# A change to a kernel

A Trainium2 kernel in Tile. Each change is traced through the code before it is run; then its result is given, and at the end why.

## The inputs

From the reference program:

~~~python
D_MODEL = 1024
BATCH = 1
SEQ = 256
DEPTH = 2
GRID_W = 64
Q_BLOCK = 128
HEAD_DIM = 64
ROPE_THETA = 10000.0
RMS_EPS = 1e-6
LN_EPS = 1e-5
A_HEADS = 4
A_KV_HEADS = 2
B_HEADS = 4
NA_WIN_H = 8
NA_WIN_W = 16
C_HEADS = 4
C_NOPE = 64
C_ROPE = 32
C_V = 64
C_Q_RANK = 192
C_KV_RANK = 128
D_CH = 256
CONV_W = 31
N_BRANCH = 4
MIX_W = 256
D_FF = 2816
N_EXPERTS = 8
TOP_K = 2
D_FF_EXPERT = 3584
ALPHA = (2 * DEPTH) ** 0.25
BETA = (8 * DEPTH) ** -0.25
D_IN = ((A_HEADS + 2 * A_KV_HEADS) * HEAD_DIM + 3 * B_HEADS * HEAD_DIM
        + C_Q_RANK + C_KV_RANK + C_ROPE + 2 * D_CH + N_BRANCH * D_MODEL)
kernel_name = 'hybrid_gated_encoder_block'
~~~

The reference program's inputs, by name, type and shape:

~~~text
x: float32 [1, 256, 1024]
ln_in_g: float32 [1024]
ln_in_b: float32 [1024]
w_in: float32 [2, 1024, 6240]
a_q_norm: float32 [2, 64]
a_k_norm: float32 [2, 64]
b_rpb: float32 [2, 4, 15, 31]
c_q_norm: float32 [2, 192]
c_kv_norm: float32 [2, 128]
c_w_uq: float32 [2, 192, 384]
c_w_ukv: float32 [2, 128, 512]
d_conv_w: float32 [2, 31, 1, 256]
d_conv_b: float32 [2, 256]
d_ln_g: float32 [2, 256]
d_ln_b: float32 [2, 256]
w_branch: float32 [2, 4, 256, 1024]
w_out: float32 [2, 1024, 1024]
ln_mix_g: float32 [2, 1024]
ln_mix_b: float32 [2, 1024]
ffn_w1: float32 [1, 1024, 2816]
ffn_w3: float32 [1, 1024, 2816]
ffn_w2: float32 [1, 2816, 1024]
moe_router: float32 [1, 1024, 8]
moe_w1: float32 [1, 8, 1024, 3584]
moe_w3: float32 [1, 8, 1024, 3584]
moe_w2: float32 [1, 8, 3584, 1024]
ln_ffn_g: float32 [2, 1024]
ln_ffn_b: float32 [2, 1024]
~~~

## The kernel

This version passes the check below.

~~~python
import math
from contextlib import ExitStack, nullcontext
import numpy as np
import concourse.bass as bass
import concourse.tile as tile
from concourse import mybir
from concourse.bass import ds
from concourse.masks import make_identity
F32 = mybir.dt.float32
F32R = mybir.dt.float32r
BF16 = mybir.dt.bfloat16
I32 = mybir.dt.int32
U32 = mybir.dt.uint32
AF = mybir.ActivationFunctionType
ALU = mybir.AluOpType
AX = mybir.AxisListType
PSUM = bass.MemoryType.PSUM
D = 1024
S = 256
DEPTH = 2
GRID_W = 64
FF = 2816
NE = 8
FFE = 3584
NU = 42
ALPHA = (2 * DEPTH) ** 0.25
LN_EPS = 1e-5
RMS_EPS = 1e-6
CONV = 31
PAD = CONV // 2
CAP = 128
NZ = 5
LAG = 2
AHEAD = 3
SM_G, SM_CQ, SM_CKV, SM_CW, SM_CB, SM_LG, SM_LB, SM_N = 0, 384, 386, 387, 449, 451, 453, 455
K_CA, K_SA, K_CC, K_SC, K_IO, K_N = 0, 128, 256, 320, 384, 512
def _units():
    seq = []
    for l in range(DEPTH):
        for c, n in (("A", 2048), ("Bqk", 2048)):
            seq += [((c, l, u), n) for u in range(2)]
        seq.append((("Bv", l, 0), 2048))
        seq += [(("C", l, u), 1408) for u in range(2)]
        seq += [(("glu", l, u), 2048) for u in range(2)]
        for n in range(4):
            seq += [(("gate", l, n, h, u), 2048) for h in range(2) for u in range(2)]
            seq.append((("branch", l, n), 2048))
        seq += [(("out", l, h, u), 2048) for h in range(2) for u in range(2)]
        if l == 0:
            seq += [(("f1", j, u), 2048) for j in range(FF // 256) for u in range(2)]
            seq += [(("f2", j), 2048) for j in range(FF // 256)]
    place, off = {}, 0
    for k, n in seq:
        place[k] = (off, n)
        off += 128 * n
    return place, off
PLACE, PRE = _units()
def trunk(tc, A, out):
    nc = tc.nc
    ctx = ExitStack()
    pool = lambda name, **kw: ctx.enter_context(tc.tile_pool(name=name, **kw))
    cst = pool("cst", bufs=1)
    rawp = pool("raw", bufs=4)
    wp = pool("w", bufs=3)
    xp = pool("x", bufs=2)
    lnp = pool("ln", bufs=1)
    zp = pool("z", bufs=1)
    small = pool("small", bufs=2)
    mm = pool("mm", bufs=4, space=PSUM)
    sps = pool("sps", bufs=2, space=PSUM)
    trp = pool("trp", bufs=2, space=PSUM)
    def f(ap):
        return ap.bitcast(F32)
    def load_gb(i):
        g = lnp.tile([128, 2 * D], F32, name="gb")
        nc.sync.dma_start(g[0:1], A["lnp"][i:i + 1])
        for c in (slice(0, D), slice(D, 2 * D)):
            nc.gpsimd.partition_broadcast(g[:, c], g[0:1, c])
        g = g.rearrange("p (a d) -> p a d", a=2)
        return g
    x_in = xp.tile([128, 2, D], F32, name="x")
    gb0 = load_gb(0)
    for t in range(2):
        nc.sync.dma_start(x_in[:, t], A["x"][t * 128:(t + 1) * 128, :])
    kc = cst.tile([128, K_N], F32, name="kc")
    ident = cst.tile([128, 128], F32, name="ident")
    make_identity(nc, ident)
    xh = cst.tile([128, 2, 8, 128], F32R, name="xh")
    xl = cst.tile([128, 2, 8, 128], F32R, name="xl")
    nhalf = cst.tile([128, 16], F32, name="nhalf")
    nc.vector.memset(nhalf, -0.5)
    def fetch(src, pool=None, tag="raw", bufs=None, n=2048, parts=1):
        raw = (pool or rawp).tile([128, 2048], F32, name="raw", tag=tag, **({"bufs": bufs} if bufs else {}))
        for i in range(parts):
            c = slice(i * n // parts, (i + 1) * n // parts)
            nc.sync.dma_start(raw[:, c], src[:, c])
        return raw
    def split(raw, n=2048, parts=2, eng=None):
        wh = wp.tile([128, 2048], F32R, name="wh")
        wl = wp.tile([128, 2048], F32R, name="wl")
        for i in range(parts):
            c = slice(i * n // parts, (i + 1) * n // parts)
            hilo(wh[:, c], wl[:, c], raw[:, c], eng)
        return wh, wl
    later, ahead = [], []
    def unit(*key):
        for _ in range(5):
            if later:
                later.pop(0)()
        if ahead:
            ahead.pop(0)()
        off, n = PLACE[key]
        src = A["wpre"]
        return split(fetch(bass.AP(tensor=src.tensor, offset=src.offset + off, ap=[[n, 128], [1, n]]), n=n), n)
    def hilo(hi, lo, src, eng=None):
        nc.scalar.activation(hi, src, AF.Copy)
        (eng or nc.vector).tensor_tensor(lo, src, f(hi), op=ALU.subtract)
    def mm3(ps, ops, start, stop):
        n = len(ops)
        for q, (i, j) in enumerate(((0, 2), (0, 3), (1, 2))):
            for k, o in enumerate(ops):
                nc.tensor.matmul(ps, o[i], o[j], start=start and q == 0 and k == 0, stop=stop and q == 2 and k == n - 1)
    def rsqrt(out, var, scale, eps):
        n = out.shape[-1]
        if scale is None:
            nc.vector.tensor_scalar(out, var, eps, None, op0=ALU.add)
        else:
            nc.vector.tensor_scalar(out, var, scale, eps, op0=ALU.mult, op1=ALU.add)
        nc.gpsimd.tensor_tensor(out, out, nhalf[:, :n], op=ALU.pow)
    def stats(xn):
        st = small.tile([128, 2, 6], F32, name="st")
        for h in range(2):
            nc.vector.bn_stats(st[:, h], xn[:, h * 512:(h + 1) * 512])
        mv = small.tile([128, 2], F32, name="mv")
        nc.vector.bn_aggr(mv, st.rearrange("p a b -> p (a b)"))
        rs = small.tile([128, 1], F32, name="rs")
        rsqrt(rs, mv[:, 1:2], None, LN_EPS)
        return mv[:, 0:1], rs
    def scaled(xn, gb, mean, rs):
        for h in range(2):
            c = slice(h * 512, (h + 1) * 512)
            nc.vector.scalar_tensor_tensor(xn[:, c], xn[:, c], mean, gb[:, 0, c],
                                           op0=ALU.subtract, op1=ALU.mult)
            nc.vector.scalar_tensor_tensor(xn[:, c], xn[:, c], rs, gb[:, 1, c],
                                           op0=ALU.mult, op1=ALU.add)
    def norm(xn, gb):
        scaled(xn, gb, *stats(xn))
    def norm_sums(xn, gb, sums):
        nm = small.tile([128, 2], F32, name="nmean")
        nc.vector.tensor_scalar(nm[:, 0:1], sums[:, 0:1], sums[:, 1:2], -1.0 / D, op0=ALU.add, op1=ALU.mult)
        nc.vector.tensor_scalar(nm[:, 1:2], nm[:, 0:1], 1.0 / 32, None, op0=ALU.mult)
        vs = small.tile([128, 2], F32, name="vs")
        rs = small.tile([128, 1], F32, name="rs")
        half = [slice(h * 512, (h + 1) * 512) for h in range(2)]
        for h in range(2):
            sq = sps.tile([128, 512], F32, name="s")
            nc.scalar.activation(sq, xn[:, half[h]], AF.Square, scale=1.0 / 32, bias=nm[:, 1:2],
                                 accum_out=vs[:, h:h + 1])
        for h in range(2):
            nc.vector.scalar_tensor_tensor(xn[:, half[h]], xn[:, half[h]], nm[:, 0:1], gb[:, 0, half[h]],
                                           op0=ALU.add, op1=ALU.mult)
        nc.vector.tensor_scalar(rs, vs[:, 0:1], vs[:, 1:2], LN_EPS, op0=ALU.add, op1=ALU.add)
        nc.gpsimd.tensor_tensor(rs, rs, nhalf[:, 0:1], op=ALU.pow)
        for h in range(2):
            nc.vector.scalar_tensor_tensor(xn[:, half[h]], xn[:, half[h]], rs, gb[:, 1, half[h]],
                                           op0=ALU.mult, op1=ALU.add)
            yield half[h]
    xn_t = [None]
    def residual_norm(t, x, ps, gb):
        if t == 0:
            xn_t[0] = xp.tile([128, 2, D], F32, name="x")
        xn = xn_t[0][:, t]
        for h in range(2):
            c = slice(h * 512, (h + 1) * 512)
            nc.vector.scalar_tensor_tensor(xn[:, c], x[:, c], ALPHA, ps[h], op0=ALU.mult, op1=ALU.add)
        norm(xn, gb)
        return xn
    def transposed(t, src):
        for j in range(2):
            ps = trp.tile([128, 4, 128], F32, name="tr")
            for i in range(4):
                k = 4 * j + i
                nc.tensor.transpose(ps[:, i], src[:, k * 128:(k + 1) * 128], ident)
            hilo(xh[:, t, 4 * j:4 * j + 4], xl[:, t, 4 * j:4 * j + 4], ps)
    def gemm_tok(keys, n, by_tile=False):
        ps = [mm.tile([128, 512], F32, name="mm") for _ in range(2)]
        per = 8 // len(keys)
        todo = []
        for u, key in enumerate(keys):
            w = unit(*key)
            todo += [(t, u, w) for t in range(2)]
            if not by_tile:
                part(todo, ps, per, n)
                todo = []
        part(sorted(todo, key=lambda a: a[0]), ps, per, n)
        return ps
    def part(todo, ps, per, n):
        for t, u, (wh, wl) in todo:
            ops = []
            for i in range(per):
                k = u * per + i
                w = slice(i * n, (i + 1) * n)
                ops.append((xh[:, t, k], xl[:, t, k], wh[:, w], wl[:, w]))
            mm3(ps[t][:, :n], ops, u == 0, (u + 1) * per == 8)
    def gemm_feat(keys):
        ps = [mm.tile([128, 2, 128], F32, name="mm") for _ in range(4)]
        for u, key in enumerate(keys):
            wh, wl = unit(*key)
            for b in range(4):
                ops = []
                for i in range(4):
                    k = u * 4 + i
                    w = slice(i * 512 + b * 128, i * 512 + (b + 1) * 128)
                    ops.append((wh[:, w], wl[:, w], xh[:, :, k], xl[:, :, k]))
                mm3(ps[b], ops, u == 0, u == 1)
        return [p.rearrange("p t c -> p (t c)") for p in ps]
    def rope(dst, src, tmp, cos, sin, n):
        h = n // 2
        heads = src.shape[1]
        b = [128, heads, n]
        nc.vector.tensor_tensor(tmp, src, cos[:, None, :].to_broadcast(b), op=ALU.mult)
        bh = [128, heads, h]
        nc.vector.tensor_tensor(dst[:, :, 0:h], src[:, :, h:n], sin[:, None, 0:h].to_broadcast(bh), op=ALU.mult)
        nc.vector.tensor_tensor(dst[:, :, h:n], src[:, :, 0:h], sin[:, None, h:n].to_broadcast(bh), op=ALU.mult)
        nc.vector.tensor_tensor(dst, dst, tmp, op=ALU.add)
    def blocks(*shapes):
        key = f"z{len(zs) % NZ}"
        z, off, out = zp.tile([128, 2048], F32, name="z", tag=key), 0, []
        zs.append(z)
        for p, a, n in shapes:
            out.append(z[:p, off:off + a * n].rearrange("p (a n) -> p a n", a=a))
            off += a * n
        return out
    zs = []
    def attend(pp, heads, qk, v, scale, bias, yh, yl):
        for h in heads:
            q, k = qk(h)
            sc = sps.tile([128, 2, S], F32, name="s")
            for t in range(2):
                nc.tensor.matmul(sc[:, t], q[:, t * 128:(t + 1) * 128], k, start=True, stop=True)
            m = scale
            p, pt = pp[h % 2]
            if bias is not None:
                nc.vector.scalar_tensor_tensor(p, sc, scale, bias(h), op0=ALU.mult, op1=ALU.add)
                sc, m = p, 1.0
            mx = small.tile([128, 2], F32, name="mx")
            nc.vector.tensor_reduce(mx, sc, axis=AX.X, op=ALU.max)
            nm = small.tile([128, 2], F32, name="nm")
            nc.vector.tensor_scalar(nm, mx, -m, None, op0=ALU.mult)
            sm = small.tile([128, 2], F32, name="sm")
            for t in range(2):
                nc.scalar.activation(p[:, t], sc[:, t], AF.Exp, scale=m, bias=nm[:, t:t + 1],
                                     accum_out=sm[:, t:t + 1])
            rc = small.tile([128, 2], F32, name="rc")
            nc.vector.reciprocal(rc, sm)
            for t in range(2):
                nc.vector.tensor_scalar(p[:, t], p[:, t], rc[:, t:t + 1], None, op0=ALU.mult)
            ptp = trp.tile([128, 2, S], F32, name="tr")
            for t in range(2):
                for kt in range(2):
                    nc.tensor.transpose(ptp[:, kt, t * 128:(t + 1) * 128], p[:, t, kt * 128:(kt + 1) * 128], ident)
            nc.scalar.activation(pt, ptp, AF.Copy)
            b = (h % 2) * 64
            yp = trp.tile([128, S], F32, name="tr")
            for kt in range(2):
                nc.tensor.matmul(yp[b:b + 64], v(h, kt), pt[:, kt], start=kt == 0, stop=kt == 1)
            hilo(yh[b:b + 64, h // 2], yl[b:b + 64, h // 2], yp[b:b + 64])
    def mixer(l, xs, gb):
        x = []
        with tc.tile_pool(name=f"mix{l}", bufs=1, reuse_waits="tile") as mp:
            with tc.manual_schedule() if l == 0 else nullcontext():
                pa = [mm.tile([128, 512], F32, name="mm") for _ in range(2)]
                wA = []
                for t in range(2):
                    x.append(xs(t))
                    wA.append(unit("A", l, t))
                    transposed(t, x[t])
                    part([(t, 0, wA[0])], pa, 4, 512)
                part([(0, 1, wA[1]), (1, 1, wA[1])], pa, 4, 512)
            if l == 0:
                nc.sync.dma_start(kc, A["kc"])
            two = (128, 2, S)
            qkA, vA, qkB = blocks((128, 3, S), (128, 2, 128), (128, 4, S))
            vB, p0, p1, pt0 = blocks(two, two, two, two)
            cw, cT = blocks((128, 1, 1280), (128, 3, S))
            cw = cw[:, 0]
            qC, kC = blocks((96, 4, S), (96, 4, S))
            vC, bb, pt1, sq = blocks(two, two, two, (128, 1, 384))
            sq = sq[:, 0]
            pp = ((p0, pt0), (p1, pt1))
            sm = mp.tile([128, SM_N], F32, name="smc")
            nc.sync.dma_start(sm, A["sm"][l])
            gt = gb()
            yT = lambda: (mp.tile([128, 2, S], F32R, name="yh", bufs=3),
                          mp.tile([128, 2, S], F32R, name="yl", bufs=3))
            for t in range(2):
                nc.scalar.activation(sq, pa[t][:, 0:384], AF.Square)
                nc.scalar.activation(vA[:, t], pa[t][:, 384:512], AF.Copy)
                ms = small.tile([128, 6], F32, name="ms")
                nc.vector.tensor_reduce(ms, sq.rearrange("p (h d) -> p h d", d=64), axis=AX.X, op=ALU.add)
                rsqrt(ms, ms, 1.0 / 64, RMS_EPS)
                xg = mp.tile([128, 384], F32, name="tk", bufs=2)
                nc.vector.tensor_tensor(xg, pa[t][:, 0:384], sm[:, SM_G:SM_G + 384], op=ALU.mult)
                xg = xg.rearrange("p (h d) -> p h d", d=64)
                tmp = sq.rearrange("p (h d) -> p h d", d=64)
                qk = mp.tile([128, 384], F32, name="tk", bufs=2)
                qk3 = qk.rearrange("p (h d) -> p h d", d=64)
                rope(qk3, xg, tmp, kc[:, K_CA + t * 64:K_CA + (t + 1) * 64],
                     kc[:, K_SA + t * 64:K_SA + (t + 1) * 64], 64)
                nc.vector.tensor_tensor(qk3, qk3, ms[:, :, None].to_broadcast([128, 6, 64]), op=ALU.mult)
                ps = trp.tile([128, 3, 128], F32, name="tr")
                for i in range(3):
                    nc.tensor.transpose(ps[:, i], qk[:, i * 128:(i + 1) * 128], ident)
                nc.scalar.activation(qkA[:, :, t * 128:(t + 1) * 128], ps, AF.Copy)
            pb = gemm_feat([("Bqk", l, 0), ("Bqk", l, 1)])
            for b in range(4):
                nc.scalar.activation(qkB[:, b], pb[b], AF.Copy)
            pv = gemm_tok([("Bv", l, 0)], 256)
            for t in range(2):
                nc.scalar.activation(vB[:, t], pv[t][:, :S], AF.Copy)
            yA = yT()
            lo64 = lambda h: slice((h // 2) * 64, (h // 2) * 64 + 64)
            attend(pp, range(4), lambda h: (qkA[lo64(h), h % 2], qkA[lo64(h), 2]),
                   lambda h, kt: vA[:, kt, lo64(h)], 0.125, None, *yA)
            nc.sync.dma_start(cw, A["cw"][l])
            pc = gemm_tok([("C", l, 0), ("C", l, 1)], 352)
            ca = mp.tile([128, 2, 352], F32, name="ca", tag="ca")
            for t in range(2):
                nc.scalar.activation(ca[:, t], pc[t][:, :352], AF.Copy)
                rc = small.tile([128, 2], F32, name="rcc")
                nc.vector.scalar_tensor_tensor(sq[:, 0:192], ca[:, t, 0:192], 1.0 / 192, ca[:, t, 0:192],
                                               op0=ALU.mult, op1=ALU.mult, accum_out=rc[:, 0:1])
                nc.vector.scalar_tensor_tensor(sq[:, 192:320], ca[:, t, 192:320], 1.0 / 128, ca[:, t, 192:320],
                                               op0=ALU.mult, op1=ALU.mult, accum_out=rc[:, 1:2])
                rsqrt(rc, rc, None, RMS_EPS)
                nc.vector.tensor_scalar(ca[:, t, 0:192], ca[:, t, 0:192], rc[:, 0:1], None, op0=ALU.mult)
                nc.vector.tensor_scalar(ca[:, t, 192:320], ca[:, t, 192:320], rc[:, 1:2], None, op0=ALU.mult)
                ps = trp.tile([128, 3, 128], F32, name="tr")
                nc.tensor.transpose(ps[:, 0], ca[:, t, 0:128], ident)
                nc.tensor.transpose(ps[0:64, 1], ca[:, t, 128:192], ident)
                nc.tensor.transpose(ps[:, 2], ca[:, t, 192:320], ident)
                tt = slice(t * 128, (t + 1) * 128)
                nc.vector.tensor_scalar(cT[:, 0, tt], ps[:, 0], sm[:, SM_CQ:SM_CQ + 1], None, op0=ALU.mult)
                nc.vector.tensor_scalar(cT[0:64, 1, tt], ps[0:64, 1], sm[0:64, SM_CQ + 1:SM_CQ + 2], None, op0=ALU.mult)
                nc.vector.tensor_scalar(cT[:, 2, tt], ps[:, 2], sm[:, SM_CKV:SM_CKV + 1], None, op0=ALU.mult)
            for t in range(2):
                tt = slice(t * 128, (t + 1) * 128)
                cos = kc[:, K_CC + t * 32:K_CC + (t + 1) * 32]
                sin = kc[:, K_SC + t * 32:K_SC + (t + 1) * 32]
                pq = mm.tile([128, 512], F32, name="mm")
                nc.tensor.matmul(pq[:, :384], cT[:, 0, tt], cw[:, 0:384], start=True, stop=False)
                nc.tensor.matmul(pq[:, :384], cT[0:64, 1, tt], cw[0:64, 384:768], start=False, stop=True)
                pk = mm.tile([128, 512], F32, name="mm")
                nc.tensor.matmul(pk, cT[:, 2, tt], cw[:, 768:1280], start=True, stop=True)
                qf = mp.tile([128, 384], F32, name="tk", bufs=2)
                qf3 = qf.rearrange("p (h d) -> p h d", d=96)
                nc.scalar.activation(qf, pq[:, :384], AF.Copy)
                tmp = sq
                t3 = tmp[:, 0:128].rearrange("p (h d) -> p h d", d=32)
                u3 = tmp[:, 128:256].rearrange("p (h d) -> p h d", d=32)
                rope(u3, qf3[:, :, 64:96], t3, cos, sin, 32)
                nc.vector.tensor_copy(qf3[:, :, 64:96], u3)
                kf = mp.tile([128, 384], F32, name="tk", bufs=2)
                kf3 = kf.rearrange("p (h d) -> p h d", d=96)
                nc.scalar.activation(kf3[:, :, 0:64], pk[:, 0:256].rearrange("p (h d) -> p h d", d=64), AF.Copy)
                nc.scalar.activation(vC[:, t], pk[:, 256:512], AF.Copy)
                k1 = tmp[:, 256:288].rearrange("p (h d) -> p h d", d=32)
                k2 = tmp[:, 288:320].rearrange("p (h d) -> p h d", d=32)
                rope(k2, ca[:, t, 320:352].rearrange("p (h d) -> p h d", d=32), k1, cos, sin, 32)
                nc.vector.tensor_copy(kf3[:, :, 64:96], k2.to_broadcast([128, 4, 32]))
                for dst, src in ((qC, qf), (kC, kf)):
                    ps = trp.tile([128, 4, 128], F32, name="tr")
                    for h in range(4):
                        nc.tensor.transpose(ps[0:96, h], src[:, h * 96:(h + 1) * 96], ident)
                    nc.scalar.activation(dst[:, :, tt], ps[0:96], AF.Copy)
            bt = {}
            def bias(h):
                nc.sync.dma_start(bb, A["biasB"][l, h])
                return bb
            yB = yT()
            hb = lambda h: slice((h % 2) * 64, (h % 2) * 64 + 64)
            attend(pp, range(4), lambda h: (qkB[hb(h), h // 2], qkB[hb(h), 2 + h // 2]),
                   lambda h, kt: vB[:, kt, h * 64:(h + 1) * 64], 0.125, bias, *yB)
            pg = gemm_feat([("glu", l, 0), ("glu", l, 1)])
            ud = mp.tile([128, 2, S + 2 * PAD], F32, name="ud")
            nc.vector.memset(ud, 0.0)
            for c in range(2):
                sg = mp.tile([128, S], F32, name="sg", bufs=2)
                nc.scalar.activation(sg, pg[2 + c], AF.Sigmoid)
                nc.vector.tensor_tensor(ud[:, c, PAD:PAD + S], pg[c], sg, op=ALU.mult)
            ac = mp.tile([128, 2, S], F32, name="ac", tag="ca")
            for c in range(2):
                w = lambda k, c=c: sm[:, SM_CW + c * CONV + k:SM_CW + c * CONV + k + 1]
                later.append(lambda c=c, w=w: nc.vector.tensor_scalar(
                    ac[:, c], ud[:, c, 0:S], w(0), sm[:, SM_CB + c:SM_CB + c + 1], op0=ALU.mult, op1=ALU.add))
                for k in range(1, CONV):
                    later.append(lambda c=c, k=k, w=w: nc.vector.scalar_tensor_tensor(
                        ac[:, c], ud[:, c, k:k + S], w(k), ac[:, c], op0=ALU.mult, op1=ALU.add))
            yC = yD = None
            merged = mp.tile([128, 2, D], F32, name="merged")
            for n in range(4):
                if n == 3:
                    while later:
                        later.pop(0)()
                    yD = yT()
                    dn = mp.tile([128, 2, S], F32, name="dn", tag="ud")
                    for t in range(2):
                        ps = trp.tile([128, S], F32, name="tr")
                        for c in range(2):
                            nc.tensor.transpose(ps[:, c * 128:(c + 1) * 128], ac[:, c, t * 128:(t + 1) * 128], ident)
                        st = small.tile([128, 2, 6], F32, name="st")
                        nc.vector.bn_stats(st[:, 0], ps)
                        mv = small.tile([128, 2], F32, name="mv")
                        nc.vector.bn_aggr(mv, st[:, 0])
                        rs = small.tile([128, 1], F32, name="rs")
                        rsqrt(rs, mv[:, 1:2], None, LN_EPS)
                        nc.vector.tensor_scalar(dn[:, t], ps, mv[:, 0:1], rs, op0=ALU.subtract, op1=ALU.mult)
                    for c in range(2):
                        ps = trp.tile([128, S], F32, name="tr")
                        for t in range(2):
                            nc.tensor.transpose(ps[:, t * 128:(t + 1) * 128], dn[:, t, c * 128:(c + 1) * 128], ident)
                        yd = mp.tile([128, S], F32, name="sg", bufs=2)
                        nc.scalar.activation(yd, ps, AF.Silu, scale=sm[:, SM_LG + c:SM_LG + c + 1],
                                             bias=sm[:, SM_LB + c:SM_LB + c + 1])
                        hilo(yD[0][:, c], yD[1][:, c], yd)
                gate = []
                for h in range(2):
                    pg = gemm_tok([("gate", l, n, h, 0), ("gate", l, n, h, 1)], 512)
                    g = mp.tile([128, 2, 512], F32, name="gate", bufs=3)
                    for t in range(2):
                        nc.scalar.activation(g[:, t], pg[t], AF.Copy)
                    nc.scalar.activation(g, g, AF.Sigmoid)
                    gate.append(g)
                if n == 1:
                    yC = yT()
                    attend(pp, range(4), lambda h: (qC[:, h], kC[:, h]),
                           lambda h, kt: vC[:, kt, h * 64:(h + 1) * 64], 96 ** -0.5, None, *yC)
                    if l == DEPTH - 1:
                        ahead.extend(lambda n=n: moe_raw.append(moe_fetch(n)) for n in range(NZ))
                yh, yl = (yA, yB, yC, yD)[n]
                wh, wl = unit("branch", l, n)
                for t in range(2):
                    for h in range(2):
                        ps = mm.tile([128, 512], F32, name="mm")
                        ops = []
                        for k in range(2):
                            w = slice(k * D + h * 512, k * D + (h + 1) * 512)
                            tt = slice(t * 128, (t + 1) * 128)
                            ops.append((yh[:, k, tt], yl[:, k, tt], wh[:, w], wl[:, w]))
                        mm3(ps, ops, True, True)
                        c = slice(h * 512, (h + 1) * 512)
                        if n == 0:
                            nc.vector.tensor_tensor(merged[:, t, c], ps, gate[h][:, t], op=ALU.mult)
                        else:
                            nc.vector.tensor_tensor(gate[h][:, t], ps, gate[h][:, t], op=ALU.mult)
                            nc.vector.tensor_tensor(merged[:, t, c], merged[:, t, c], gate[h][:, t], op=ALU.add)
                    if n == 3:
                        transposed(t, merged[:, t])
            po = [gemm_tok([("out", l, h, 0), ("out", l, h, 1)], 512, by_tile=h == 1) for h in range(2)]
            return lambda t: residual_norm(t, x[t], [po[0][t], po[1][t]], gt)
    def swiglu(fp, ps):
        s = fp.tile([128, 256], F32, name="fs", bufs=2)
        nc.scalar.activation(s, ps[:, 0:256], AF.Silu)
        nc.vector.tensor_tensor(s, ps[:, 256:512], s, op=ALU.mult)
        return s
    def ffn(xs, gb):
        with tc.tile_pool(name="ffn", bufs=1, reuse_waits="tile") as fp:
            x = []
            for t in range(2):
                x.append(xs(t))
                transposed(t, x[t])
            gt = gb()
            nj = FF // 256
            hh, hl = [], []
            z, = blocks((128, 4, 512))
            for _ in range(NZ - 1):
                zs.append(None)
            for j in range(nj):
                ps = gemm_tok([("f1", j, 0), ("f1", j, 1)], 512)
                tr = trp.tile([128, 2, S], F32, name="tr")
                for t in range(2):
                    s = swiglu(fp, ps[t])
                    for i in range(2):
                        nc.tensor.transpose(tr[:, i, t * 128:(t + 1) * 128], s[:, i * 128:(i + 1) * 128], ident)
                if j < 2:
                    a, b = (z[:, i].bitcast(F32R).rearrange("p (t s) -> p t s", t=2) for i in (2 * j, 2 * j + 1))
                else:
                    a = fp.tile([128, 2, S], F32R, name="hh", bufs=nj - 2)
                    b = fp.tile([128, 2, S], F32R, name="hl", bufs=nj - 2)
                hilo(a, b, tr)
                hh.append(a)
                hl.append(b)
            po = [[mm.tile([128, 512], F32, name="mm") for _ in range(2)] for _ in range(2)]
            def second(j, t, wh, wl):
                tt = slice(t * 128, (t + 1) * 128)
                for h in range(2):
                    ops = []
                    for k in range(2):
                        w = slice(k * D + h * 512, k * D + (h + 1) * 512)
                        ops.append((hh[j][:, k, tt], hl[j][:, k, tt], wh[:, w], wl[:, w]))
                    mm3(po[t][h], ops, j == 0, j == nj - 1)
            for j in range(nj - 2):
                w = unit("f2", j)
                for t in range(2):
                    second(j, t, *w)
            ws = [(j, unit("f2", j)) for j in (nj - 2, nj - 1)]
            for t in range(2):
                for j, w in ws:
                    second(j, t, *w)
            return lambda t: residual_norm(t, x[t], po[t], gt)
    order = []
    for j in range(FFE // 256 + LAG):
        order += [2 * j, 2 * j + 1] * (j < FFE // 256) + [28 + j - LAG] * (j >= LAG)
    moe_raw = []
    def moe_fetch(n):
        return fetch(A["wmoe"][0, order[n]], zp, f"z{n}")
    def moe(xs, gb):
        with tc.tile_pool(name="moe", bufs=1, reuse_waits="tile") as ep:
            nj = FFE // 256
            src = A["wmoe"]
            ready = {}
            count = [0]
            places = [(zp, f"z{n}", None) for n in range(NZ)] + [(rawp, "raw", None)] * 4 + [(ep, "raw2", None)]
            places += [(lnp, "gb", None), (xp, "x", None)]
            ring = len(places)
            def prefetch(i, p, tag, n):
                ready[0, order[i]] = fetch(src[0, order[i]], p, tag, n)
            def block(e, i, inner):
                last = e == NE - 1 and i in order[-2:]
                if inner:
                    raw = fetch(src[e, i], *places[count[0] % NZ])
                    count[0] += 1
                elif (e, i) in ready:
                    raw = ready.pop((e, i))
                else:
                    while places[count[0] % ring][1] == "gb" and (e * NU + order.index(i)) > NE * NU - 36:
                        count[0] += 1
                    raw = fetch(src[e, i], *places[count[0] % ring], parts=2 if last else 1)
                    count[0] += 1
                return split(raw, parts=2 if e == NE - 1 and i in order[-8:] else 1)
            for n in range(NZ, ring - 2):
                prefetch(n, *places[n])
            for n in range(NZ):
                ready[0, order[n]] = moe_raw[n]
            count[0] = ring - 2
            first_parts = []
            def first_split():
                first_parts.append(split(ready.pop((0, order[len(first_parts)])), eng=nc.gpsimd))
            iota = kc[:, K_IO:K_IO + 128]
            rt = ep.tile([128, 8, NE], F32, name="rt")
            nc.sync.dma_start(rt, A["router"])
            tri = ep.tile([128, 2, 128], BF16, name="tri")
            nc.vector.memset(tri, 1.0)
            nc.gpsimd.affine_select(tri[:, 0], tri[:, 0], pattern=[[1, 128]], compare_op=ALU.is_gt, fill=0.0,
                                    base=0, channel_multiplier=-1)
            xT = ep.tile([128, 2, 8, 128], F32, name="rxT", tag="xe")
            sh = [128, 2, NE]
            pos = ep.tile(sh, F32, name="pos")
            selb = ep.tile(sh, BF16, name="selb")
            top = ep.tile(sh, F32, name="top")
            idx = ep.tile([128, 2, 8], U32, name="idx")
            oh2 = ep.tile([128, 2, 2, NE], F32, name="oh2")
            pp = sps.tile([128, 2, NE], F32, name="s")
            x, lps, sel = [], [], []
            flat = lambda a, t: a[:, t].rearrange("p k c -> p (k c)")
            def logits(t, copies):
                lps.append(sps.tile([NE, 128], F32, name="s"))
                for j in range(2):
                    ps = trp.tile([128, 4, 128], F32, name="tr")
                    for i in range(4):
                        k = 4 * j + i
                        nc.tensor.transpose(ps[:, i], x[t][:, k * 128:(k + 1) * 128], ident)
                    copies[j](xT[:, t, 4 * j:4 * j + 4], ps)
                for j in range(2):
                    for k in range(4 * j, 4 * j + 4):
                        nc.tensor.matmul(lps[t], rt[:, k], xT[:, t, k], start=k == 0, stop=k == 7)
            def by_token(t):
                lgT = ep.tile([NE, 128], F32, name="lgT", tag="fs", bufs=2)
                nc.scalar.activation(lgT, lps[t], AF.Copy)
                lp = trp.tile([128, NE], F32, name="tr")
                nc.tensor.transpose(lp, lgT, ident[0:NE, 0:NE])
                lg = ep.tile([128, NE], F32, name="lg", bufs=2)
                nc.scalar.activation(lg, lp, AF.Copy)
                return lg
            def two(t, lg):
                nc.vector.max(top[:, t], lg)
                nc.vector.max_index(idx[:, t], top[:, t], lg)
                sel.append(ep.tile([128, NE], F32, name="sel", bufs=2))
                nc.vector.tensor_tensor(oh2[:, t], iota[:, None, 0:NE].to_broadcast([128, 2, NE]),
                                        idx[:, t, 0:2, None].to_broadcast([128, 2, NE]), op=ALU.is_equal)
                nc.vector.tensor_tensor(selb[:, t], oh2[:, t, 0], oh2[:, t, 1], op=ALU.add)
                if t:
                    nc.tensor.matmul(pp[:, 1], tri[:, 1], selb[:, 0], start=True, stop=False)
                nc.tensor.matmul(pp[:, t], tri[:, 0], selb[:, t], start=t == 0, stop=True)
                nc.vector.tensor_tensor(sel[t], oh2[:, t, 0], oh2[:, t, 1], op=ALU.add)
            def place(t):
                nc.vector.scalar_tensor_tensor(pos[:, t], pp[:, t], 1.0, sel[t], op0=ALU.add, op1=ALU.mult)
                nc.vector.tensor_scalar(pos[:, t], pos[:, t], 1.0, None, op0=ALU.subtract)
            def spin(n):
                ps = mm.tile([128, 512], F32, name="mm")
                for _ in range(n):
                    nc.tensor.matmul(ps[:, 0:256], tri[:, 1], tri.rearrange("p a c -> p (a c)"), start=True, stop=True)
            scopy = lambda dst, src: nc.scalar.activation(dst, src, AF.Copy)
            region = ExitStack()
            region.enter_context(tc.manual_schedule())
            first_split()
            x.append(xs(0))
            first_split()
            x.append(xs(1))
            scopy(flat(xh, 0), x[0])
            logits(0, (scopy, scopy))
            lg0 = by_token(0)
            logits(1, (scopy, nc.vector.tensor_copy))
            nc.vector.tensor_tensor(flat(xl, 0), x[0], f(flat(xh, 0)), op=ALU.subtract)
            hilo(flat(xh, 1), flat(xl, 1), x[1], nc.gpsimd)
            two(0, lg0)
            spin(3)
            place(0)
            first_split()
            lg1 = by_token(1)
            spin(4)
            two(1, lg1)
            spin(4)
            place(1)
            for t in range(2):
                nc.scalar.mul(x[t], x[t], ALPHA)
            gate = ep.tile(sh, F32, name="egate")
            w2 = ep.tile([128, 2], F32, name="rw2")
            w1 = ep.tile([128, 2], F32, name="rw1")
            acc = x
            sums = ep.tile([128, 2, 2], F32, name="sums")
            def weights(*_):
                nc.vector.tensor_scalar(w1, w2, 1.0, None, op0=ALU.add)
                nc.vector.reciprocal(w1, w1)
                nc.vector.tensor_tensor(w2, w2, w1, op=ALU.mult)
                for t in range(2):
                    nc.vector.tensor_scalar(gate[:, t], oh2[:, t, 0], w1[:, t:t + 1], None, op0=ALU.mult)
                    nc.vector.scalar_tensor_tensor(gate[:, t], oh2[:, t, 1], w2[:, t:t + 1], gate[:, t],
                                                   op0=ALU.mult, op1=ALU.add)
            def places_of(e, off):
                oh = ep.tile([128, 2, 256], F32R, name="ohe")
                for t in range(2):
                    for i in range(2):
                        nc.vector.tensor_scalar(oh[:, t, i * 128:(i + 1) * 128], iota, float(off),
                                                pos[:, t, e + i:e + i + 1], op0=ALU.add, op1=ALU.is_equal)
                return oh
            def gather(xe, oh, ks):
                for k in ks:
                    ps = mm.tile([128, 2, 256], F32, name="mm")
                    for b, a in enumerate((xh, xl)):
                        for t in range(2):
                            nc.tensor.matmul(ps[:, b], a[:, t, k], oh[:, t], start=t == 0, stop=t == 1)
                    if k % 2:
                        nc.scalar.activation(xe[:, k], ps, AF.Copy)
                    else:
                        nc.vector.tensor_copy(xe[:, k], ps)
            new_xe = lambda: ep.tile([128, 8, 2, 256], F32R, name="xe")
            class Expert:
                def __init__(self, e, oh, xe, inner=False):
                    self.e, self.oh, self.xe, self.inner = e, oh, xe, inner
                    self.s0 = (e % 2) * 128
                    self.ps, self.s, self.h, self.py = {}, {}, {}, None
                def first(self, j, u, wh, wl):
                    if u == 0:
                        self.ps[j] = mm.tile([128, 512], F32, name="mm")
                    c, ops = slice(self.s0, self.s0 + 128), []
                    for i in range(4):
                        w = slice(i * 512, (i + 1) * 512)
                        k = 4 * u + i
                        ops.append((self.xe[:, k, 0, c], self.xe[:, k, 1, c], wh[:, w], wl[:, w]))
                    mm3(self.ps[j], ops, u == 0, u == 1)
                def act(self, j):
                    self.s[j] = swiglu(ep, self.ps.pop(j))
                def turn(self, j):
                    s = self.s.pop(j)
                    tr = trp.tile([128, 2, 128], F32, name="tr")
                    for i in range(2):
                        nc.tensor.transpose(tr[:, i], s[:, i * 128:(i + 1) * 128], ident)
                    h = ep.tile([128, 2, 2, 128], F32R, name="eh", bufs=3)
                    hilo(h[:, 0], h[:, 1], tr)
                    self.h[j] = h
                def turn_places(self):
                    tr = trp.tile([128, 2, 128], F32, name="tr")
                    for t in range(2):
                        nc.tensor.transpose(tr[:, t], f(self.oh[:, t, self.s0:self.s0 + 128]), ident)
                    self.ohT = ep.tile([128, 2, 128], F32R, name="ohT")
                    nc.scalar.activation(self.ohT, tr, AF.Copy)
                def second(self, j, wh, wl):
                    if j == 0:
                        self.py = [sps.tile([128, 512], F32, name="s") for _ in range(2)]
                    h = self.h.pop(j)
                    for ks in ((0,), (1,)) if j == nj - 1 else ((0, 1),):
                        for half in range(2):
                            ops = []
                            for k in ks:
                                w = slice(k * D + half * 512, k * D + (half + 1) * 512)
                                ops.append((h[:, 0, k], h[:, 1, k], wh[:, w], wl[:, w]))
                            mm3(self.py[half], ops, j == 0, j == nj - 1 and 1 in ks)
                def evacuate(self):
                    inner = self.inner
                    self.y = ep.tile([128, 2, D], F32R, name="ey", tag="raw2" if inner else "ey")
                    for h in range(2):
                        c = slice(h * 512, (h + 1) * 512)
                        hilo(self.y[:, 0, c], self.y[:, 1, c], self.py[h])
                def add(self, *parts):
                    for t, h in parts or ((0, 0), (0, 1), (1, 0), (1, 1)):
                        c = slice(h * 512, (h + 1) * 512)
                        ps = mm.tile([128, 512], F32, name="mm")
                        nc.tensor.matmul(ps, self.ohT[:, t], self.y[:, 0, c], start=True, stop=False)
                        nc.tensor.matmul(ps, self.ohT[:, t], self.y[:, 1, c], start=False, stop=True)
                        nc.vector.scalar_tensor_tensor(acc[t][:, c], ps, gate[:, t, self.e:self.e + 1], acc[t][:, c],
                                                       op0=ALU.mult, op1=ALU.add, accum_out=sums[:, t, h:h + 1])
            oh, xe = places_of(0, 0), new_xe()
            nc.vector.tensor_tensor(w2, top[:, :, 1], top[:, :, 0], op=ALU.subtract)
            nc.scalar.activation(w2, w2, AF.Exp)
            gather(xe, oh, range(8))
            weights()
            region.close()
            pc = sps.tile([128, NE], F32, name="s")
            for t in range(2):
                nc.tensor.matmul(pc, tri[:, 1], selb[:, t], start=t == 0, stop=t == 1)
            most = ep.tile([128, 1], F32, name="most")
            nc.vector.tensor_reduce(most, pc, axis=AX.X, op=ALU.max)
            mosti = ep.tile([128, 1], I32, name="mosti")
            nc.vector.tensor_copy(mosti, most)
            over = nc.values_load(mosti[0:1, 0:1], min_val=0, max_val=S)
            steps = [(e, i) for e in range(NE) for i in order]
            after = {}
            def at(n, fn, *args):
                after.setdefault(n, []).append((fn, args))
            def next_pair(e):
                box[0] = (places_of(e, 0), None)
            def next_xe(ks):
                o, x2 = box[0]
                if x2 is None:
                    x2 = new_xe()
                    box[0] = (o, x2)
                gather(x2, o, ks)
            box = [None]
            parts, ex = {}, {}
            n0 = len(order)
            with tc.manual_schedule():
                for n in range(AHEAD):
                    parts[n] = first_parts[n]
                for n, (e, i) in enumerate(steps):
                    if n % n0 == 0:
                        if e % 2 == 0 and e:
                            oh, xe = box[0]
                        ex[e] = Expert(e, oh, xe)
                        at(n + 4, ex[e].turn_places) if e == 0 else None
                        if e:
                            p = ex.pop(e - 1)
                            at(n + 2, p.add, (0, 0), (0, 1))
                            at(n + 3, p.add, (1, 0), (1, 1))
                            at(n + 4, ex[e].turn_places)
                        if e % 2 and e + 1 < NE:
                            at(n + 8, next_pair, e + 1)
                            at(n + n0 - 3, next_xe, (0, 1, 2))
                            at(n + n0 - 2, next_xe, (3, 4, 5))
                            at(n + n0 - 1, next_xe, (6, 7))
                    x_ = ex[e]
                    if i < 28:
                        x_.first(i // 2, i % 2, *parts.pop(n))
                        if i % 2:
                            x_.act(i // 2)
                            at(n + 1, x_.turn, i // 2)
                    else:
                        x_.second(i - 28, *parts.pop(n))
                        if i == NU - 1:
                            x_.evacuate()
                    if n + AHEAD < len(steps):
                        parts[n + AHEAD] = block(*steps[n + AHEAD], False)
                    for fn, args in after.pop(n, ()):
                        fn(*args)
                    if n == len(steps) - 20:
                        gt = gb()
                ex[NE - 1].add()
                with tc.If(over > CAP):
                    for g in range(0, NE, 2):
                        oh, xe = places_of(g, CAP), new_xe()
                        gather(xe, oh, range(8))
                        for e in (g, g + 1):
                            x_ = Expert(e, oh, xe, inner=True)
                            x_.turn_places()
                            for i in order:
                                w = block(e, i, True)
                                if i < 28:
                                    x_.first(i // 2, i % 2, *w)
                                    if i % 2:
                                        x_.act(i // 2)
                                        x_.turn(i // 2)
                                else:
                                    x_.second(i - 28, *w)
                            x_.evacuate()
                            x_.add()
            for t in range(2):
                for c in norm_sums(acc[t], gt, sums[:, t]):
                    nc.sync.dma_start(out[t * 128:(t + 1) * 128, c], acc[t][:, c])
    def first(t):
        if t == 0:
            st_in[:] = [stats(x_in[:, i]) for i in range(2)]
        scaled(x_in[:, t], gb0, *st_in[t])
        return x_in[:, t]
    st_in = []
    xs = first
    for l in range(DEPTH):
        xs = mixer(l, xs, lambda l=l: load_gb(1 + 2 * l))
        if l % 2 == 0:
            xs = ffn(xs, lambda: load_gb(2))
    moe(xs, lambda: load_gb(4))
    ctx.close()
def _halves(n):
    return np.concatenate([np.arange(0, n, 2), np.arange(1, n, 2)])
def _constants():
    def table(rot):
        t = np.arange(S)
        nf = rot // 4
        inv = (np.float32(10000.0) ** (-np.arange(nf, dtype=np.float32) / np.float32(nf))).astype(np.float32)
        row = (t // GRID_W).astype(np.float32)
        col = (t % GRID_W).astype(np.float32)
        ang = np.concatenate([row[:, None] * inv, col[:, None] * inv], axis=-1).astype(np.float32)
        return np.cos(ang).astype(np.float32), np.sin(ang).astype(np.float32)
    kc = np.zeros((128, K_N), np.float32)
    for rot, c0, s0 in ((64, K_CA, K_SA), (32, K_CC, K_SC)):
        cos, sin = table(rot)
        for t in range(2):
            r = slice(t * 128, (t + 1) * 128)
            kc[:, c0 + t * rot:c0 + (t + 1) * rot] = np.concatenate([cos[r], cos[r]], axis=1)
            kc[:, s0 + t * rot:s0 + (t + 1) * rot] = np.concatenate([-sin[r], sin[r]], axis=1)
    kc[:, K_IO:K_IO + 128] = np.arange(128, dtype=np.float32)[None, :]
    return kc
def _layout(inp):
    w_in, w_br, w_out = (np.asarray(inp[k]) for k in ("w_in", "w_branch", "w_out"))
    f1, f3, f2 = (np.asarray(inp[k])[0] for k in ("ffn_w1", "ffn_w3", "ffn_w2"))
    wpre = np.empty((PRE,), np.float32)
    hv = _halves(64)
    qh = np.concatenate([h * 64 + hv for h in (0, 2, 1, 3)])
    colA = np.concatenate([qh, 256 + hv, 320 + hv, np.arange(384, 512)])
    colC = np.concatenate([np.arange(1280, 1600), 1600 + _halves(32)])
    start = {"Bqk": 512, "glu": 1632}
    for key, (off, n) in PLACE.items():
        kind = key[0]
        if kind in ("A", "Bqk", "C", "glu"):
            _, l, u = key
            rows = w_in[l, u * 512:(u + 1) * 512]
            if kind == "A":
                blk = rows[:, colA]
            elif kind == "C":
                blk = rows[:, colC]
            else:
                blk = rows[:, start[kind]:start[kind] + 512]
        elif kind == "Bv":
            blk = w_in[key[1]][:, 1024:1280]
        elif kind == "gate":
            _, l, b, h, u = key
            c = 2144 + b * D + h * 512
            blk = w_in[l, u * 512:(u + 1) * 512, c:c + 512]
        elif kind == "branch":
            blk = w_br[key[1], key[2]]
        elif kind == "out":
            _, l, h, u = key
            blk = w_out[l, u * 512:(u + 1) * 512, h * 512:(h + 1) * 512]
        elif kind == "f1":
            _, j, u = key
            r, c = slice(u * 512, (u + 1) * 512), slice(j * 256, (j + 1) * 256)
            blk = np.concatenate([f1[r, c], f3[r, c]], axis=1)
        else:
            blk = f2[key[1] * 256:(key[1] + 1) * 256]
        kt = blk.shape[0] // 128
        wpre[off:off + 128 * n] = blk.reshape(kt, 128, -1).transpose(1, 0, 2).reshape(-1)
    m1, m3, m2 = (np.asarray(inp[k])[0] for k in ("moe_w1", "moe_w3", "moe_w2"))
    nj = FFE // 256
    wmoe = np.empty((NE, NU, 128, 2048), np.float32)
    g = wmoe[:, :28].reshape(NE, nj, 2, 128, 4, 2, 256)
    for i, m in enumerate((m1, m3)):
        g[:, :, :, :, :, i, :] = m.reshape(NE, 2, 4, 128, nj, 256).transpose(0, 4, 1, 3, 2, 5)
    wmoe[:, 28:] = m2.reshape(NE, nj, 2, 128, D).transpose(0, 1, 3, 2, 4).reshape(NE, nj, 128, 2048)
    sm = np.zeros((DEPTH, 128, SM_N), np.float32)
    aq, ak = np.asarray(inp["a_q_norm"])[:, hv], np.asarray(inp["a_k_norm"])[:, hv]
    cq, ckv = np.asarray(inp["c_q_norm"]), np.asarray(inp["c_kv_norm"])
    cvw, cvb = np.asarray(inp["d_conv_w"]), np.asarray(inp["d_conv_b"])
    dg, db = np.asarray(inp["d_ln_g"]), np.asarray(inp["d_ln_b"])
    for l in range(DEPTH):
        for h in range(4):
            sm[l, :, h * 64:(h + 1) * 64] = aq[l]
        for h in range(2):
            sm[l, :, 256 + h * 64:256 + (h + 1) * 64] = ak[l]
        sm[l, :, SM_CQ] = cq[l, :128]
        sm[l, :64, SM_CQ + 1] = cq[l, 128:]
        sm[l, :, SM_CKV] = ckv[l]
        for c in range(2):
            r = slice(c * 128, (c + 1) * 128)
            sm[l, :, SM_CW + c * CONV:SM_CW + (c + 1) * CONV] = cvw[l, :, 0, r].T
            sm[l, :, SM_CB + c] = cvb[l, r]
            sm[l, :, SM_LG + c] = dg[l, r]
            sm[l, :, SM_LB + c] = db[l, r]
    uq, ukv = np.asarray(inp["c_w_uq"]), np.asarray(inp["c_w_ukv"])
    cu = np.concatenate([h * 96 + np.concatenate([np.arange(64), 64 + _halves(32)]) for h in range(4)])
    ck = np.concatenate([h * 128 + np.arange(64) for h in range(4)] + [h * 128 + 64 + np.arange(64) for h in range(4)])
    cw = np.zeros((DEPTH, 128, 1280), np.float32)
    cw[:, :, 0:384] = uq[:, :128][:, :, cu]
    cw[:, :64, 384:768] = uq[:, 128:][:, :, cu]
    cw[:, :, 768:1280] = ukv[:, :, ck]
    rpb = np.asarray(inp["b_rpb"])
    rows = S // GRID_W
    tok = np.arange(S)
    r, c = tok // GRID_W, tok % GRID_W
    dr = r[None, :] - r[:, None] + 7
    dc = np.clip(c[None, :] - c[:, None] + 15, 0, 30)
    c0 = np.clip(c - 8, 0, GRID_W - 16)
    ok = (c[None, :] >= c0[:, None]) & (c[None, :] < c0[:, None] + 16)
    bias = np.full((DEPTH, 4, S, S), -1.0e30, np.float32)
    qi, ki = np.nonzero(ok)
    bias[:, :, qi, ki] = rpb[:, :, dr[qi, ki], dc[qi, ki]]
    biasB = bias.reshape(DEPTH, 4, 2, 128, S).transpose(0, 1, 3, 2, 4)
    lnp = np.stack([np.stack([np.asarray(inp[n + "_g"])[l] if l is not None else np.asarray(inp[n + "_g"]),
                              np.asarray(inp[n + "_b"])[l] if l is not None else np.asarray(inp[n + "_b"])])
                    for n, l in (("ln_in", None), ("ln_mix", 0), ("ln_ffn", 0), ("ln_mix", 1), ("ln_ffn", 1))]).reshape(-1, 2 * D)
    router = np.asarray(inp["moe_router"])[0].reshape(8, 128, NE).transpose(1, 0, 2)
    arrays = {"x": np.asarray(inp["x"])[0], "wpre": wpre, "wmoe": wmoe, "sm": sm, "cw": cw, "biasB": biasB,
              "lnp": lnp, "router": router, "kc": _constants()}
    return {k: np.ascontiguousarray(v) for k, v in arrays.items()}
def kernel(**inputs):
    import concourse.bacc as bacc
    from concourse.bass_utils import run_bass_kernel_spmd
    arrays = _layout(inputs)
    nc = bacc.Bacc("TRN2", target_bir_lowering=False, num_devices=1)
    aps = {k: nc.dram_tensor(k, v.shape, mybir.dt.from_np(v.dtype), kind="ExternalInput").ap()
           for k, v in arrays.items()}
    out = nc.dram_tensor("y", (S, D), F32, kind="ExternalOutput").ap()
    with tile.TileContext(nc) as tc:
        trunk(tc, aps, out)
    r = run_bass_kernel_spmd(nc, [arrays], core_ids=[0])
    return r.results[0]["y"].reshape(1, S, D)
~~~

## The check

Each version is built for the chip and then run in the instruction-level simulator with its race detector on. The run must end, and the outputs must be finite and agree with the reference within bounds. A version can fail by a data race, a semaphore race, a deadlock, NaN or inf, wrong values, a read of memory that it has not written, or a refusal by the build. The simulator fills memory that was never written with NaN and refuses most reads of bytes that still belong to an earlier tile. Tile gives a tile its slot at its first write; tiles of one tag take their slots in the order in which the code first writes them, while other ready work may be reordered; a deadlock over slots is found when the kernel is built.

## Change 1, to the kernel above

~~~diff
--- before.py
+++ after.py
@@ -521,7 +521,8 @@
             ready = {}
             count = [0]
             places = [(zp, f"z{n}", None) for n in range(NZ)] + [(rawp, "raw", None)] * 4 + [(ep, "raw2", None)]
-            places += [(lnp, "gb", None), (xp, "x", None)]
+            first_places = places
+            places = places[:2] + [(lnp, "gb", None), (xp, "x", None)] + places[2:]
             ring = len(places)
             def prefetch(i, p, tag, n):
                 ready[0, order[i]] = fetch(src[0, order[i]], p, tag, n)
@@ -539,10 +540,9 @@
                     count[0] += 1
                 return split(raw, parts=2 if e == NE - 1 and i in order[-8:] else 1)
             for n in range(NZ, ring - 2):
-                prefetch(n, *places[n])
+                prefetch(n, *first_places[n])
             for n in range(NZ):
                 ready[0, order[n]] = moe_raw[n]
-            count[0] = ring - 2
             first_parts = []
             def first_split():
                 first_parts.append(split(ready.pop((0, order[len(first_parts)])), eng=nc.gpsimd))
~~~

### Trace

1. Hunk by hunk.
 - Hunk 1: the plain tail append of `(lnp, "gb", None), (xp, "x", None)` goes. The old ten-entry list is kept as `first_places`. `places` becomes z0, z1, gb, x, z2, z3, z4, raw×4, raw2, so `ring` stays 12.
 - Hunk 2: the prologue prefetch for n = 5..9 indexes `first_places`, and `count[0] = ring - 2` goes, so `count` starts at 0. The pools and tags touched are zp z0..z4, rawp raw, ep raw2, lnp gb and xp x.

2. Prologue. `range(NZ, ring - 2)` is 5..9. `first_places[5..8]` is raw and `[9]` is raw2, the same tags as before. The name `places` is rebound to a new list, and slicing does not alter `first_places`, so index 9 exists. `ready` holds steps 0..9: five come from `moe_raw` (tags z0..z4) and five from this loop. These fetches are unaffected.

3. Main ring, first trips. `first_split` consumes steps 0..2. `block` is called for step 3 at n=0, and steps 3..9 come from `ready`. Step 10 (called at n=7) has count 0 and takes z0, whose former tile was split at step 0. Step 11 takes z1, 12 gb, 13 x, 14 z2, 15 z3, 16 z4, 17..20 raw and 21 raw2. Is any old occupant still unread? z4 held step 4, split at n=1; raw2 held step 9, split at n=6. Every occupant has its last reader earlier in the code.

4. Tags gb and x on the first use. lnp has one slot. The preceding gb tile is mixer 1's `gt`, last read in `residual_norm`, which `xs(0)` and `xs(1)` run before the main loop. xp has two slots: mixer 1's output stays live as `acc`, while its input's slot is free once those residuals are done. Each streamed x tile is read only by its own `split`, so one slot suffices. Shapes agree: 2048 fp32 per partition is 8 KiB for gb, x and raw.

5. Middle and late trips. Step s has count s-10, so gb falls on s = 12, 24, ..., 300. The guard tests `> NE * NU - 36`, which is > 300, so step 300 still uses gb. That block is issued at n=297. `gt = gb()` comes at n = 336-20 = 316, after the split of step 300. At s=312 count 302 is gb and is skipped to 303, which is x. The same happens at s=323 (314 to 315) and s=334 (326 to 327). After s=335 count is 329. Therefore no main-ring block takes gb after `gt` is loaded.

6. The list has another user: `raw = fetch(src[e, i], *places[count[0] % NZ])` for `inner`. With NZ = 5, the old first five entries were z0..z4. What are they now? They are z0, z1, gb, x, z2. No guard against gb stands on this branch; the `while` sits only under `else`.

7. Running the inner loop by hand: count 329 % 5 = 4 takes z2, 330 takes z0, 331 takes z1, and 332 % 5 = 2 takes `(lnp, "gb", None)`. So the fourth inner block of g=0, e=0 first-writes a new gb tile.

8. Who owns the gb slot there? `gt` was first written by `load_gb(4)` at n=316. Its readers are in `norm_sums(acc[t], gt, sums[:, t])`, namely `gb[:, 0, half[h]]` and `gb[:, 1, half[h]]`, which stand after the `tc.If`. lnp has `bufs=1`, and the fetch passes `bufs=None`, so there is no second slot.

9. Could the readers go first? They read `acc`, which the inner `x_.add()` writes; those adds depend on all the expert's blocks, the fourth included. The If is also a scheduling unit within `manual_schedule`. The fetch therefore waits for the release of `gt`, the release waits for `norm_sums`, and `norm_sums` waits for the If containing the fetch. That is a cycle.

10. Does the runtime value of `over` matter? No: the body of `tc.If(over > CAP)` is traced and given slots at build whatever the router selects. An unexecuted branch does not spare the build.

11. The other inner tags: x has one slot free beside `acc`, so it can proceed. z3 and z4 simply go unused. Raw2 is shared with the inner `ey`, and the main ring's last raw2 tile is already split, so that tag brings no second cycle.

12. Weighing: the main stream is sound, but the overflow branch requests the only gb slot while `gt` is live across it. This is certain on every schedule and is met when slots are assigned, before any value is computed. The forecast is a slot deadlock found at build.

Verdict before the run: it deadlocks (chance of passing: 4 in 100).

### Result

The version deadlocked.

~~~text
DeadlockException: Deadlock detected!
Tile raw_13249 (needed by I-13124, BassTileConditionalBlock from kernel.py::778) is waiting for a slot of tag 'gb' of pool 'ln' (bufs=1); all of that tag's slots are held by gb_12698.
If the tiles on a line above must be live at the same time, raise bufs= for their tag or give some of them another tag.
  line 931, in kernel: with tile.TileContext(nc) as tc:
~~~

## Trying a fix

Steps 6 to 9 found this fault: `raw_13249`, needed by conditional block I-13124, waits for tag `gb` of pool `ln`, whose one slot `gb_12698` holds. The inner branch still indexes reordered `places` modulo `NZ`; it needs the z-only prefix that `first_places` keeps.

~~~diff
--- before.py
+++ after.py
@@ -530,5 +530,5 @@
                 last = e == NE - 1 and i in order[-2:]
                 if inner:
-                    raw = fetch(src[e, i], *places[count[0] % NZ])
+                    raw = fetch(src[e, i], *first_places[count[0] % NZ])
                     count[0] += 1
                 elif (e, i) in ready:
~~~

The first five entries of `first_places` are z0 to z4, so the conditional asks for neither `gb` nor `x`. The main ring keeps its new order. Its last `gb` fetch, step 300, is split before `gt` is loaded at n=316, and the guard skips later ones. No tile or byte is added. The remaining risk is a second slot conflict hidden behind this one in the reordered ring; the walk of its first trip shows none, so a pass is very likely. Chance of passing: 95 in 100.

The patched version passed the check.

The pass confirms that the conditional block no longer closes a cycle over slots and that the reordered main ring holds for the check; the patched version was not run on a chip. Whether the router's values ran the overflow branch is not shown. The patch cures the fault: the inner stream returns to z0 to z4. It gives up no part of the change in the main ring.

## Why change 1 failed

A tile waits while all slots of its tag are held; the message states this rule, and the code supplies the cycle through `norm_sums(acc[t], gt, sums[:, t])`. The unchanged fetch in the inner branch was protected in the passing kernel only by the order of `places`, whose first five entries were z0 to z4.

On a chip. The build stops while the instructions are being ordered, so no program exists and nothing reaches a chip.

The trace in hindsight. Steps 6 to 9 decided it and hold. Recounted for step 5: `ring` is 12, step 300 is the last to use gb and is fetched at n = 297, and the skips at 312, 323 and 334 leave `count` at 329. The failing run bears out step 10, since the build stopped over slots before any router value existed. The pass of the patched version bears out steps 3, 4 and 5 for the check: the reordered main ring, with gb and x in early places, builds and runs. The claim of step 11 about x in the inner branch stays untested, since the patched version no longer asks for x there.

To carry over. When a list of slot choices is reordered, find every index into it, a shorter modulus on a rarely taken branch included. For each tag newly reached, check whether all its slots are held by tiles that are still read after that branch.
